# A change to a kernel

A Trainium2 kernel in Tile for eight cores. Each change is traced through the code before it is run; then its result is given, and at the end why.

## The inputs

From the reference program:

~~~python
D_MODEL = 1024
BATCH = 1
SEQ = 512
DEPTH = 1
ATTN_HEADS = 8
HEAD_DIM = 64
ATTN_WIDTH = ATTN_HEADS * HEAD_DIM
LRU_WIDTH = D_MODEL - ATTN_WIDTH
LRU_BLOCKS = 8
LRU_BLOCK_DIM = LRU_WIDTH // LRU_BLOCKS
MIX_WIDTH = ATTN_WIDTH + LRU_WIDTH
IN_WIDTH = 4 * ATTN_WIDTH + 2 * LRU_WIDTH
MOBA_BLOCK = 256
MOBA_TOPK = 3
QUERY_CHUNK = 8
CONV_WIDTH = 4
LRU_C = 8.0
ROPE_THETA = 10000.0
EPS = 1e-6
kernel_name = "hymba_moba_rglru_block"
_drawn_inputs = setup_float32
def setup_float32(seed: int = 0) -> dict:
    key = jax.random.key(0)
    ks = jax.random.split(key, 20)
    f32 = jnp.float32
    nrm = lambda k, shape, s: jax.random.normal(k, shape, f32) * s
    u = jax.random.uniform(ks[13], (DEPTH, LRU_WIDTH), f32, 0.9, 0.999)
    a0 = u ** (1.0 / LRU_C)
    lru_lambda = jnp.log(a0) - jnp.log1p(-a0)
    return {
        "x": nrm(ks[0], (BATCH, SEQ, D_MODEL), 1.0),
        "c": nrm(ks[1], (BATCH, D_MODEL), 1.0),
        "w_mod": nrm(ks[2], (DEPTH, D_MODEL, 3 * D_MODEL), 0.5 * D_MODEL ** -0.5),
        "b_mod": nrm(ks[3], (DEPTH, 3 * D_MODEL), 0.01),
        "norm_gain": 1.0 + nrm(ks[4], (DEPTH, D_MODEL), 0.02),
        "w_in": nrm(ks[5], (DEPTH, D_MODEL, IN_WIDTH), D_MODEL ** -0.5),
        "conv_w": nrm(ks[6], (DEPTH, CONV_WIDTH, LRU_WIDTH), CONV_WIDTH ** -0.5),
        "conv_b": nrm(ks[7], (DEPTH, LRU_WIDTH), 0.01),
        "w_rgate": nrm(ks[8], (DEPTH, LRU_BLOCKS, LRU_BLOCK_DIM, LRU_BLOCK_DIM), LRU_BLOCK_DIM ** -0.5),
        "b_rgate": nrm(ks[9], (DEPTH, LRU_BLOCKS, LRU_BLOCK_DIM), 0.01),
        "w_igate": nrm(ks[10], (DEPTH, LRU_BLOCKS, LRU_BLOCK_DIM, LRU_BLOCK_DIM), LRU_BLOCK_DIM ** -0.5),
        "b_igate": nrm(ks[11], (DEPTH, LRU_BLOCKS, LRU_BLOCK_DIM), 0.01),
        "lru_lambda": lru_lambda,
        "attn_out_gain": 1.0 + nrm(ks[14], (DEPTH, ATTN_WIDTH), 0.02),
        "lru_out_gain": 1.0 + nrm(ks[15], (DEPTH, LRU_WIDTH), 0.02),
        "w_out": nrm(ks[16], (DEPTH, MIX_WIDTH, D_MODEL), MIX_WIDTH ** -0.5),
        "final_gain": 1.0 + nrm(ks[17], (D_MODEL,), 0.02),
    }
def setup_float32(seed=0):
    import zlib
    import numpy as np
    out = dict(_drawn_inputs(seed))
    spreads = {}
    factors = {'b_mod': 6.109,
     'norm_gain': 8.0,
     'conv_b': 8.0,
     'w_rgate': 2.699,
     'b_rgate': 64.0,
     'b_igate': 64.0,
     'attn_out_gain': 34.192,
     'lru_out_gain': 32.214,
     'final_gain': 8.583}
    for name, (base, spread) in spreads.items():
        noise = np.random.default_rng([zlib.crc32(name.encode()), seed]).standard_normal(out[name].shape)
        drawn = base * np.exp(spread * noise) if base else spread * noise
        out[name] = __import__('jax').numpy.asarray(drawn.astype(out[name].dtype))
    for name, factor in factors.items():
        out[name] = (out[name] * factor).astype(out[name].dtype)
    return out
def setup_inputs():
    return {k: jnp.asarray(v).astype(jnp.bfloat16) for k, v in setup_float32(0).items()}
~~~

## The kernel

This version passes the check below. Lines that stand in the diff are not repeated here, as marked.

~~~python
# ... lines 1 to 3 stand in the diff
B = mybir.dt.bfloat16
H = mybir.dt.float16
# ... lines 6 to 11 stand in the diff
    return {
        "conv_w": (None, None, ALL),
        "conv_b": (None, ALL),
        "w_rgate": (None, ALL, None, None),
        "b_rgate": (None, ALL, None),
        "w_igate": (None, ALL, None, None),
        "b_igate": (None, ALL, None),
        "lru_lambda": (None, ALL),
        "attn_out_gain": (None, ALL),
        "lru_out_gain": (None, ALL),
    }
# ... lines 23 to 84 stand in the diff
            sp.dma_start(out=xres[h * 64:(h + 1) * 64, :], in_=ins["x"][0, bass.ds(pid * 64, 64), h * 512:(h + 1) * 512])
            sp.dma_start(out=fgb[h * 64:(h + 1) * 64, :], in_=ins["final_gain"][None, h * 512:(h + 1) * 512].to_broadcast([64, 512]))
        wo = T("wo", [128, 8, 1024], B)
        for r in range(0, 8, 2):
            for h in range(2):
                sp.dma_start(
                    out=wo[h * 64:(h + 1) * 64, r:r + 2, :],
                    in_=ins["w_out"][0, h * 512 + r * 64:h * 512 + (r + 2) * 64, :].rearrange("(r p) c -> p r c", p=64),
                )
# ... lines 94 to 340 stand in the diff
        z1 = T("z1", [128, 512], F)
        z2 = T("z2", [128, 512], F)
# ... lines 343 to 355 stand in the diff
        with tc.collective(replica_groups=GROUPS, shared_outs=[big[:]], sems=1, stream="out") as cc:
            cc.remote_dma_broadcast_einops(big[:], o[:], remote_sem=cc.sems[0], repeat="R p f -> S p R f")
            cc.wait_inc(cc.sems[0], 16, acquire=[big[:]])
        ov = out[0].rearrange("(r t) (h c) -> h t r c", r=8, h=2)
        sp.dma_start(out=ov[0], in_=big[0:64])
        s.dma_start(out=ov[1], in_=big[64:128])
~~~

## The check

Each version is built for the chip and then run in the instruction-level simulator with its race detector on. The run must end, and the outputs must be finite and agree with the reference within bounds. A version can fail by a data race, a semaphore race, a deadlock, NaN or inf, wrong values, a read of memory that it has not written, or a refusal by the build. The simulator fills memory that was never written with NaN and refuses most reads of bytes that still belong to an earlier tile. Tile gives a tile its slot at its first write; tiles of one tag take their slots in the order in which the code first writes them, while other ready work may be reordered; a deadlock over slots is found when the kernel is built.

## Change 1, to the kernel above

~~~diff
--- before.py
+++ after.py
@@ -1,3 +1,4 @@
+import math
 import numpy as np
 from concourse import mybir, bass
 F = mybir.dt.float32
@@ -6,6 +7,7 @@
 A = mybir.AluOpType
 AF = mybir.ActivationFunctionType
 AX = mybir.AxisListType
+ET = mybir.EngineType
 ALL = ("core_a", "core_b", "hbm")
 GROUPS = [list(range(8))]
 def input_shard_spec():
@@ -23,62 +25,52 @@
 def rope_table():
     pos = np.arange(512, dtype=np.float32)
     inv = 10000.0 ** (-np.arange(0, 64, 2, dtype=np.float32) / 64)
-    ang = pos[:, None] * inv[None, :].astype(np.float32)
+    ang = (pos[:, None] * inv[None, :].astype(np.float32)).T
     c, s = np.cos(ang), np.sin(ang)
-    t = np.stack([np.concatenate([c, c], 1), np.concatenate([s, -s], 1)], 1)
-    return np.ascontiguousarray(t.reshape(4, 128, 2, 64).transpose(1, 0, 2, 3).reshape(128, 512)).astype(np.float16)
+    t = np.stack([np.concatenate([c, c, c, c]), np.concatenate([s, -s, s, -s])], 1)
+    return np.ascontiguousarray(t.reshape(128, 1024)).astype(np.float16)
 def kernel(tc, ins, outs):
     nc = tc.nc
     v, s, g, t, sp = nc.vector, nc.scalar, nc.gpsimd, nc.tensor, nc.sync
     out = outs[0]
-    pid = nc.partition_id()
     with (
         tc.sbuf_pool(name="sb", bufs=1) as pool,
-        tc.tile_pool(name="ps", bufs=2, space=bass.MemoryType.PSUM) as pp,
+        tc.tile_pool(name="ps", bufs=8, space=bass.MemoryType.PSUM) as pp,
+        tc.manual_schedule(engines={ET.PE, ET.Activation, ET.DVE, ET.Pool, ET.SP}),
     ):
         def T(name, shape, dt):
             return pool.tile(shape, dt, name=name)
-        def P(tag, shape, dt=F):
-            return pp.tile(shape, dt, name=tag, tag=tag)
-        sm = T("sm", [40, 128], B)
-        g.dma_start(out=sm[0:8, :], in_=ins["c"][0].rearrange("(k p) -> k p", p=128))
-        g.dma_start(out=sm[8:16, :], in_=ins["norm_gain"][0].rearrange("(k p) -> k p", p=128))
-        g.dma_start(out=sm[16:40, :], in_=ins["b_mod"][0].rearrange("(k p) -> k p", p=128))
+        def P(name, shape, dt=F):
+            return pp.tile(shape, dt, name=name, tag="b")
+        x = [T(f"x{j}", [128, 1024], B) for j in range(4)]
+        sm = T("sm", [32, 128], B)
+        prm = T("prm", [10, 64], B)
+        s.dma_start(out=sm[0:8, :], in_=ins["c"][0].rearrange("(k p) -> k p", p=128))
+        s.dma_start(out=prm[8:9, :], in_=ins["lru_lambda"][:, :])
+        for j in range(4):
+            sp.dma_start(out=x[j][:], in_=ins["x"][0, j * 128:(j + 1) * 128, :])
+        pid = sp.partition_id()
         wm = T("wm", [128, 8, 256], B)
         sp.dma_start(out=wm[:], in_=ins["w_mod"][0, :, bass.ds(pid * 256, 256)].rearrange("(k p) c -> p k c", p=128))
-        x = [T(f"x{j}", [128, 1024], B) for j in range(4)]
-        for j in range(4):
-            sp.dma_start(out=x[j][:], in_=ins["x"][0, j * 128:(j + 1) * 128, :])
-        wraw = {}
-        rope = T("rope", [128, 4, 2, 64], H)
+        wg1 = T("wxv", [128, 8, 2, 64], B)
+        wg2 = T("wqk", [128, 8, 2, 64], B)
+        wg3 = T("wzz", [128, 8, 2, 64], B)
+        rope = T("rope", [128, 2, 512], H)
         rt = nc.inline_tensor(rope_table())
-        for name, g0 in (("lz", 4), ("qk", 0), ("vz", 2)):
-            w = T("w" + name, [128, 8, 2, 64], B)
-            for i in range(2):
-                sp.dma_start(
-                    out=w[:, :, i, :],
-                    in_=ins["w_in"][0, :, bass.ds(pid * 64 + (g0 + i) * 512, 64)].rearrange("(k p) c -> p k c", p=128),
-                )
-            wraw[name] = w
-            if name == "lz":
-                sp.dma_start(out=rope[:].rearrange("p a b c -> p (a b c)"), in_=rt[:])
-        lp = T("lp", [128, 16], B)
-        wg = T("wg", [64, 2, 64], B)
-        s.dma_start(out=wg[:, 0, :], in_=ins["w_rgate"][0, 0])
-        s.dma_start(out=wg[:, 1, :], in_=ins["w_igate"][0, 0])
-        s.dma_start(out=lp[0:64, 0:4], in_=ins["conv_w"][0].rearrange("k c -> c k"))
-        s.dma_start(out=lp[0:64, 4:5], in_=ins["conv_b"].rearrange("a c -> c a"))
-        s.dma_start(out=lp[64:128, 4:5], in_=ins["conv_b"].rearrange("a c -> c a"))
-        s.dma_start(out=lp[0:64, 5:6], in_=ins["b_rgate"][0].rearrange("a c -> c a"))
-        s.dma_start(out=lp[64:128, 5:6], in_=ins["b_igate"][0].rearrange("a c -> c a"))
-        s.dma_start(out=lp[0:64, 6:7], in_=ins["lru_lambda"].rearrange("a c -> c a"))
-        s.dma_start(out=lp[0:64, 7:8], in_=ins["lru_out_gain"].rearrange("a c -> c a"))
-        agb = T("agb", [128, 64], B)
-        s.dma_start(out=agb[:], in_=ins["attn_out_gain"][:, :].to_broadcast([128, 64]))
         wmg = T("wmg", [128, 8, 128], B)
+        def wload(w, i, grp):
+            sp.dma_start(
+                out=w[:, :, i, :],
+                in_=ins["w_in"][0, :, bass.ds(pid * 64 + grp * 512, 64)].rearrange("(k p) c -> p k c", p=128),
+            )
+        wload(wg1, 0, 4)
+        wload(wg1, 1, 2)
+        wload(wg2, 0, 0)
+        wload(wg2, 1, 1)
+        sp.dma_start(out=rope[:].rearrange("p b c -> p (b c)"), in_=rt[:])
+        wload(wg3, 0, 3)
+        wload(wg3, 1, 5)
         sp.dma_start(out=wmg[:], in_=ins["w_mod"][0, :, bass.ds(pid * 128 + 2048, 128)].rearrange("(k p) c -> p k c", p=128))
-        bmg = T("bmg", [128, 128], B)
-        sp.dma_start(out=bmg[:], in_=ins["b_mod"][:, bass.ds(pid * 128 + 2048, 128)].to_broadcast([128, 128]))
         xres = T("xres", [128, 512], B)
         fgb = T("fgb", [128, 512], B)
         for h in range(2):
@@ -94,247 +86,343 @@
         ones = T("ones", [128, 128], B)
         ident = T("ident", [128, 128], B)
         identh = T("identh", [128, 128], H)
+        perm = T("perm", [128, 128], H)
         maskq = T("maskq", [128, 128], B)
         maskk = T("maskk", [128, 128], B)
         zer = T("zer", [128, 128], B)
         istk = T("istk", [128, 64], F)
         sel = T("sel", [128, 128], F)
         pair = T("pair", [128, 128], F)
-        onesf = T("onesf", [128, 128], F)
-        mhalf = T("mhalf", [128, 4], F)
+        eps = T("eps", [128, 1], F)
+        one1 = T("one1", [128, 1], F)
+        lnh = T("lnh", [128, 1], F)
+        NEG = -1.0e30
         v.memset(ones[:], 1.0)
         v.memset(zer[:], 0.0)
-        v.memset(onesf[:], 1.0)
-        v.memset(mhalf[:], -0.5)
-        NEG = -1.0e30
         g.affine_select(ident[:], ones[:], [[-1, 128]], A.is_equal, 0.0, base=0, channel_multiplier=1)
-        v.tensor_copy(identh[:], ident[:])
+        g.dma_start(out=sm[8:16, :], in_=ins["norm_gain"][0].rearrange("(k p) -> k p", p=128))
+        g.dma_start(out=sm[16:32, :], in_=ins["b_mod"][0, 0:2048].rearrange("(k p) -> k p", p=128))
+        bg = T("bg", [8, 128], B)
+        g.dma_start(out=bg[:], in_=ins["b_mod"][0, 2048:3072].rearrange("(k p) -> k p", p=128))
+        g.dma_start(out=prm[0:4, :], in_=ins["conv_w"][0])
+        g.dma_start(out=prm[4:5, :], in_=ins["conv_b"][:, :])
+        g.dma_start(out=prm[5:6, :], in_=ins["b_rgate"][0])
+        g.dma_start(out=prm[6:7, :], in_=ins["b_igate"][0])
+        g.dma_start(out=prm[7:8, :], in_=ins["attn_out_gain"][:, :])
+        g.dma_start(out=prm[9:10, :], in_=ins["lru_out_gain"][:, :])
+        wgb = T("wgb", [128, 2, 128], B)
+        v.memset(eps[:], 1e-6)
+        v.memset(one1[:], 1.0)
+        v.memset(lnh[:], math.log(0.5))
+        v.memset(wgb[:], 0.0)
+        for i, n in enumerate(("w_rgate", "w_igate")):
+            for h in range(2):
+                g.dma_start(out=wgb[h * 64:(h + 1) * 64, i, h * 64:(h + 1) * 64], in_=ins[n][0, 0])
         g.affine_select(maskq[:], zer[:], [[-1, 128]], A.is_ge, NEG, base=0, channel_multiplier=1)
         g.affine_select(maskk[:], zer[:], [[1, 128]], A.is_ge, NEG, base=0, channel_multiplier=-1)
-        v.tensor_tensor(istk[:], ident[:, 0:64], ident[:, 64:128], A.add)
-        v.memset(sel[:], 0.0)
-        v.memset(sel[0:64, 0:64], 1.0)
-        v.memset(sel[64:128, 64:128], 1.0)
-        v.tensor_copy(pair[:, 0:64], istk[:])
-        v.tensor_copy(pair[:, 64:128], istk[:])
-        smt_p = P("tp", [128, 40], B)
-        t.transpose(smt_p[:], sm[:], ident[0:40, 0:40])
-        smt = T("smt", [128, 40], F)
+        v.tensor_copy(identh[:], ident[:])
+        cT_p = P("cT", [128, 8], B)
+        t.transpose(cT_p[:], sm[0:8, :], ident[0:8, 0:8])
+        cf = T("cf", [128, 8], F)
+        v.tensor_copy(cf[:], cT_p[:])
+        cm = T("cm", [128, 8], F)
+        v.tensor_scalar(cm[:], cf[:], -80.0, None, A.max)
+        ce = T("ce", [128, 8], F)
+        s.activation(ce[:], cm[:], AF.Exp, scale=-1.0)
+        cd1 = T("cd1", [128, 8], F)
+        v.tensor_scalar(cd1[:], ce[:], 1.0, None, A.add)
+        cr = T("cr", [128, 8], F)
+        v.reciprocal(cr[:], cd1[:])
+        cact = T("cact", [128, 8], H)
+        v.tensor_tensor(cact[:], cf[:], cr[:], A.mult)
+        xT = T("xT", [128, 8, 512], H)
+        hT = T("hT", [128, 8, 512], H)
+        ssA = T("ssA", [128, 4], F)
+        ssB = T("ssB", [128, 4], F)
+        bB = T("bB", [128, 4], F)
+        lx = T("lx", [128, 4], F)
+        rstd = T("rstd", [128, 4], F)
+        junkA = T("junkA", [128, 512], B)
+        junkB = T("junkB", [128, 512], B)
+        tps = {}
+        def sq(j):
+            c = slice(j, j + 1)
+            s.activation(junkA[:], x[j][:, 0:512], AF.Square, accum_out=ssA[:, c])
+            v.scalar_tensor_tensor(junkB[:], x[j][:, 512:1024], 1.0, x[j][:, 512:1024], A.mult, A.mult, accum_out=ssB[:, c])
+            v.tensor_scalar(bB[:, c], ssB[:, c], 1.0 / 1024, 1e-6, A.mult, A.add)
+        def xt(j):
+            c = slice(j, j + 1)
+            s.activation(lx[:, c], ssA[:, c], AF.Ln, scale=1.0 / 1024, bias=bB[:, c])
+            s.activation(rstd[:, c], lx[:, c], AF.Exp, scale=-0.5)
+            dg = T(f"dg{j}", [128, 128], H)
+            v.tensor_scalar(dg[:], ident[:], rstd[:, c], None, A.mult)
+            for h in range(2):
+                tps[j, h] = P(f"xp{j}{h}", [128, 4, 128])
+                for k in range(4):
+                    kk = h * 4 + k
+                    t.matmul(tps[j, h][:, k, :], x[j][:, kk * 128:(kk + 1) * 128], dg[:], start=(k == 0), stop=(k == 3), skip_group_check=True)
+        def xe(j):
+            v.tensor_copy(xT[:, 0:4, j * 128:(j + 1) * 128], tps[j, 0][:])
+            s.copy(xT[:, 4:8, j * 128:(j + 1) * 128], tps[j, 1][:])
+        sq(0)
+        xt(0)
+        sq(1)
+        xe(0)
+        xt(1)
+        sq(2)
+        smt_p = P("smtp", [128, 32], B)
+        t.transpose(smt_p[:], sm[:], ident[0:32, 0:32])
+        smt = T("smt", [128, 32], F)
         v.tensor_copy(smt[:], smt_p[:])
-        cth = T("cth", [128, 8], F)
-        chalf = T("chalf", [128, 8], F)
-        cact = T("cact", [128, 8], H)
-        s.activation(cth[:], smt[:, 0:8], AF.Tanh, scale=0.5)
-        v.tensor_scalar(chalf[:], smt[:, 0:8], 0.5, None, A.mult)
-        v.scalar_tensor_tensor(cact[:], cth[:], 1.0, chalf[:], A.add, A.mult)
-        mod_p = P("mi", [128, 2])
+        pm_p = P("pmp", [128, 10])
+        t.matmul(pm_p[:], prm[:, None, :].to_broadcast([10, 2, 64]), ident[0:10, 0:10], start=True, stop=True)
+        pm = T("pm", [128, 10], F)
+        v.tensor_copy(pm[:], pm_p[:])
+        xe(1)
+        xt(2)
+        sq(3)
+        xe(2)
+        xt(3)
+        lam = pm[:, 8:9]
+        lab = T("lab", [128, 1], F)
+        lex = T("lex", [128, 1], F)
+        lln = T("lln", [128, 1], F)
+        lmx = T("lmx", [128, 1], F)
+        spl = T("spl", [128, 1], F)
+        c4 = T("c4", [128, 1], F)
+        c4n = T("c4n", [128, 1], F)
+        c8n = T("c8n", [128, 1], F)
+        v.scalar_tensor_tensor(lab[:], lam, -1.0, lam, A.mult, A.max)
+        s.activation(lex[:], lab[:], AF.Exp, scale=-1.0)
+        s.activation(lln[:], lex[:], AF.Ln, bias=one1[:])
+        v.tensor_scalar(lmx[:], lam, -1.0, 0.0, A.mult, A.max)
+        mod_p = P("modp", [128, 2])
         for m in range(2):
             for k in range(8):
-                t.matmul(mod_p[:, m:m + 1], wm[:, k, m * 128:(m + 1) * 128], cact[:, k:k + 1], start=(k == 0), stop=(k == 7))
+                t.matmul(mod_p[:, m:m + 1], wm[:, k, m * 128:(m + 1) * 128], cact[:, k:k + 1], start=(k == 0), stop=(k == 7), skip_group_check=True)
         mod = T("mod", [128, 2], F)
         v.tensor_copy(mod[:], mod_p[:])
         modx = T("modx", [128, 8, 2], F)
         with tc.collective(replica_groups=GROUPS, shared_outs=[modx[:]], sems=1, stream="mod") as cc:
-            inc = cc.remote_dma_broadcast_einops(modx[:], mod[:], remote_sem=cc.sems[0], repeat="R p f -> S p R f")
+            cc.remote_dma_broadcast_einops(modx[:], mod[:], remote_sem=cc.sems[0], repeat="R p f -> S p R f")
             cc.wait_inc(cc.sems[0], 16, acquire=[modx[:]])
+        xe(3)
+        v.tensor_tensor(spl[:], lln[:], lmx[:], A.add)
+        v.tensor_scalar(c4[:], spl[:], 4.0, None, A.mult)
+        v.tensor_scalar(c4n[:], spl[:], -4.0, None, A.mult)
+        v.tensor_scalar(c8n[:], spl[:], -8.0, None, A.mult)
+        hb = T("hb", [128, 2], F)
+        v.tensor_scalar(hb[:], pm[:, 5:7], 0.5, None, A.mult)
+        ag5 = T("ag5", [128, 1], F)
+        lg5 = T("lg5", [128, 1], F)
+        v.tensor_scalar(ag5[:], pm[:, 7:8], 0.5, None, A.mult)
+        v.tensor_scalar(lg5[:], pm[:, 9:10], 0.5, None, A.mult)
+        cd = T("cd", [64, 4, 64], B)
+        for k in range(4):
+            v.tensor_scalar(cd[:, k, :], ident[0:64, 0:64], pm[0:64, k:k + 1], None, A.mult)
         mm = T("mm", [128, 16], F)
         v.tensor_tensor(mm[:], modx[:].rearrange("p r f -> p (r f)"), smt[:, 16:32], A.add)
-        shb = T("shb", [128, 8], B)
         G = T("G", [128, 8], F)
         v.scalar_tensor_tensor(G[:], mm[:, 8:16], 1.0, smt[:, 8:16], A.add, A.mult)
-        v.tensor_copy(shb[:], mm[:, 0:8])
-        xT = [T(f"xT{j}", [128, 8, 128], B) for j in range(4)]
-        ssx = T("ssx", [128, 4], F)
-        junk = T("junk", [128, 1024], B)
+        for k in range(8):
+            if k in (3, 7):
+                s.activation(hT[:, k, :], xT[:, k, :], AF.Identity, scale=G[:, k:k + 1], bias=mm[:, k:k + 1])
+            else:
+                v.tensor_scalar(hT[:, k, :], xT[:, k, :], G[:, k:k + 1], mm[:, k:k + 1], A.mult, A.add)
+        def proj(name, w, ks=range(8), p=None):
+            p = p or P(name, [128, 512])
+            wf = w[:].rearrange("p k a b -> p k (a b)")
+            for k in ks:
+                t.matmul(p[:], wf[:, k, :], hT[:, k, :], start=(k == 0), stop=(k == 7))
+            return p
+        xv = proj("xv", wg1)
+        xl = T("xl", [64, 515], B)
+        v.memset(xl[:, 0:3], 0.0)
+        s.copy(xl[:, 3:515], xv[0:64, :])
+        vT = T("vT", [64, 512], B)
+        s.copy(vT[:], xv[64:128, :])
+        pv = perm[:].rearrange("p (a b c) -> p a b c", a=2, b=2)
+        iv = ident[:].rearrange("p (a b c) -> p a b c", a=2, b=2)
+        for b in range(2):
+            v.tensor_copy(pv[:, :, b, :], iv[:, :, 1 - b, :])
+        qk = proj("qk", wg2, range(0, 4))
+        cp = P("cp", [128, 256])
+        for k in range(4):
+            for h in range(2):
+                t.matmul(cp[h * 64:(h + 1) * 64, :], cd[:, k, :], xl[:, k + 256 * h:k + 256 * h + 256], start=(k == 0), stop=(k == 3), skip_group_check=True)
+        proj("qk", wg2, range(4, 8), qk)
+        xc = T("xc", [128, 256], B)
+        s.activation(xc[:], cp[:], AF.Identity, bias=pm[:, 4:5])
+        gp = P("gp", [128, 2, 256])
+        for i in range(2):
+            t.matmul(gp[:, i, :], wgb[:, i, :], xc[:], start=(i == 0), stop=(i == 1), skip_group_check=True)
+        mA = T("mA", [128, 512], H)
+        mB = T("mB", [128, 512], H)
+        v.tensor_tensor(mA[:], qk[:], rope[:, 0, :], A.mult)
+        v.tensor_tensor(mB[:], qk[:], rope[:, 1, :], A.mult)
+        th = T("th", [128, 2, 256], F)
+        s.activation(th[:, 0, :], gp[:, 0, :], AF.Tanh, scale=0.5, bias=hb[:, 0:1])
+        s.activation(th[:, 1, :], gp[:, 1, :], AF.Tanh, scale=0.5, bias=hb[:, 1:2])
+        aa = T("aa", [128, 256], F)
+        a2 = T("a2", [128, 256], F)
+        tt = T("tt", [128, 256], F)
+        s.activation(tt[:], th[:, 0, :], AF.Tanh, scale=c4[:], bias=c4[:])
+        s.activation(a2[:], th[:, 0, :], AF.Exp, scale=c8n[:], bias=c8n[:])
+        zz = proj("zz", wg3, range(0, 4))
+        qkr = P("qkr", [128, 512])
+        t.matmul(qkr[:], identh[:], mA[:], start=True, stop=False)
+        t.matmul(qkr[:], perm[:], mB[:], start=False, stop=True)
+        qT = T("qT", [64, 512], H)
+        kT = T("kT", [64, 512], H)
+        s.copy(qT[:], qkr[0:64, :])
+        v.tensor_copy(kT[:], qkr[64:128, :])
+        proj("zz", wg3, range(4, 8), zz)
+        gx = T("gx", [128, 256], B)
+        ww = T("ww", [128, 256], F)
+        v.scalar_tensor_tensor(gx[:], th[:, 1, :], 1.0, xc[:], A.add, A.mult)
+        v.scalar_tensor_tensor(ww[:], a2[:], 1.0, tt[:], A.add, A.mult)
+        s.activation(aa[:], th[:, 0, :], AF.Exp, scale=c4n[:], bias=c4n[:])
+        thz = T("thz", [128, 512], F)
+        sz = T("sz", [128, 512], B)
+        s.activation(thz[:], zz[:], AF.Tanh, scale=0.5)
+        lw = T("lw", [128, 256], F)
+        nn = T("nn", [128, 256], B)
+        s.activation(lw[:], ww[:], AF.Ln)
+        s.activation(nn[:], lw[:], AF.Exp, scale=0.5, bias=lnh[:])
+        vt_p = P("vtp", [128, 4, 64], B)
         for j in range(4):
-            tp = P("tp", [128, 8, 128], B)
-            for k in range(8):
-                t.transpose(tp[:, k, :], x[j][:, k * 128:(k + 1) * 128], ident[:])
-            if j % 2 == 0:
-                v.tensor_copy(xT[j][:], tp[:])
-            else:
-                s.copy(xT[j][:], tp[:])
-            s.activation(junk[:], x[j][:], AF.Square, accum_out=ssx[:, j:j + 1])
-        msx = T("msx", [128, 4], F)
-        rstd = T("rstd", [128, 4], F)
-        v.tensor_scalar(msx[:], ssx[:], 1.0 / 1024, 1e-6, A.mult, A.add)
-        g.tensor_tensor(rstd[:], msx[:], mhalf[:], A.pow)
-        vz = T("vz", [128, 4, 129], B)
-        v.memset(vz[:, :, 0:1], 1.0)
-        lz = T("lz", [128, 4, 128], B)
-        qkf = T("qkf", [128, 4, 128], F)
-        qkT = T("qkT", [64, 2, 512], H)
-        dst = {"lz": lambda j: lz[:, j, :], "qk": lambda j: qkf[:, j, :], "vz": lambda j: vz[:, j, 1:129]}
-        for name in ("lz", "qk", "vz"):
-            w = wraw[name][:].rearrange("p k a b -> p k (a b)")
-            ws = T("ws" + name, [128, 8, 128], H)
-            for k in range(8):
-                v.tensor_scalar(ws[:, k, :], w[:, k, :], G[:, k:k + 1], None, A.mult)
-            bp = P("mi", [128, 128])
-            for k in range(8):
-                t.matmul(bp[:], shb[:, k:k + 1].to_broadcast([128, 128]), w[:, k, :], start=(k == 0), stop=(k == 7))
-            bb = T("bb" + name, [128, 128], F)
-            s.copy(bb[:], bp[:])
-            for j in range(4):
-                pj = P("pj", [128, 128])
-                for k in range(8):
-                    t.matmul(pj[:], xT[j][:, k, :], ws[:, k, :], start=(k == 0), stop=(k == 7))
-                v.scalar_tensor_tensor(dst[name](j), pj[:], rstd[:, j:j + 1], bb[:], A.mult, A.add)
-                if name == "qk":
-                    e = g if j < 2 else v
-                    m = T(f"rm{j}", [128, 2, 2, 64], F)
-                    qr = T(f"qr{j}", [128, 2, 64], H)
-                    e.tensor_tensor(
-                        m[:],
-                        qkf[:, j, :].rearrange("p (a c) -> p a c", a=2)[:, None, :, :].to_broadcast([128, 2, 2, 64]),
-                        rope[:, j, :, None, :].to_broadcast([128, 2, 2, 64]),
-                        A.mult,
-                    )
-                    e.tensor_tensor(qr[:, :, 0:32], m[:, 0, :, 0:32], m[:, 1, :, 32:64], A.add)
-                    e.tensor_tensor(qr[:, :, 32:64], m[:, 0, :, 32:64], m[:, 1, :, 0:32], A.add)
-                    tp = P("tp", [64, 2, 128], H)
-                    for i in range(2):
-                        t.transpose(tp[:, i, :], qr[:, i, :], identh[:])
-                    s.copy(qkT[:, :, j * 128:(j + 1) * 128], tp[:])
-            if name == "lz":
-                spl = T("spl", [64, 1], F)
-                c4 = T("c4", [64, 1], F)
-                c4n = T("c4n", [64, 1], F)
-                s.activation(spl[:], lp[0:64, 6:7], AF.Softplus, scale=-1.0)
-                v.tensor_scalar(c4[:], spl[:], 4.0, None, A.mult)
-                v.tensor_scalar(c4n[:], spl[:], -4.0, None, A.mult)
-                lpf = T("lpf", [128, 8], F)
-                v.tensor_copy(lpf[0:64, :], lp[0:64, 0:8])
-                v.tensor_copy(lpf[64:128, 4:6], lp[64:128, 4:6])
-                hb = T("hb", [128, 1], F)
-                v.tensor_scalar(hb[:], lpf[:, 5:6], 0.5, None, A.mult)
-                g5 = T("g5", [64, 1], F)
-                v.tensor_scalar(g5[:], lpf[0:64, 7:8], 0.5, None, A.mult)
-                cd = T("cd", [64, 4, 128], B)
-                for k in range(4):
-                    for h in range(2):
-                        v.tensor_scalar(cd[:, k, h * 64:(h + 1) * 64], ident[0:64, 0:64], lpf[0:64, k:k + 1], None, A.mult)
-                lzT = P("tp", [128, 512], B)
-                for j in range(4):
-                    t.transpose(lzT[:, j * 128:(j + 1) * 128], lz[:, j, :], ident[:])
-                xl = T("xl", [64, 515], B)
-                v.memset(xl[:, 0:3], 0.0)
-                s.copy(xl[:, 3:515], lzT[0:64, :])
-                thz = T("thz", [128, 512], F)
-                szl = T("szl", [64, 512], B)
-                s.activation(thz[64:128, :], lzT[64:128, :], AF.Tanh, scale=0.5)
-                v.scalar_tensor_tensor(szl[:], thz[64:128, :], 1.0, lzT[64:128, :], A.add, A.mult)
-                cp = P("mi", [128, 512])
-                for k in range(4):
-                    t.matmul(cp[:], cd[:, k, :], xl[:, k:k + 512], start=(k == 0), stop=(k == 3))
-                xc = T("xc", [128, 512], B)
-                s.activation(xc[:], cp[:], AF.Identity, bias=lpf[:, 4:5])
-                gp = P("mi", [128, 512])
-                t.matmul(gp[:], wg[:].rearrange("p a b -> p (a b)"), xc[0:64, :], start=True, stop=True)
-                th = T("th", [128, 512], F)
-                s.activation(th[:], gp[:], AF.Tanh, scale=0.5, bias=hb[:])
-                aa = T("aa", [64, 512], F)
-                s.activation(aa[:], th[0:64, :], AF.Exp, scale=c4n[:], bias=c4n[:])
-                tt = T("tt", [64, 512], F)
-                s.activation(tt[:], th[0:64, :], AF.Tanh, scale=c4[:], bias=c4[:])
-                a2 = T("a2", [64, 512], F)
-                g.tensor_tensor(a2[:], aa[:], aa[:], A.mult)
-                gx = T("gx", [64, 512], B)
-                v.scalar_tensor_tensor(gx[:], th[64:128, :], 1.0, xc[64:128, :], A.add, A.mult)
-                ww = T("ww", [64, 512], F)
-                v.scalar_tensor_tensor(ww[:], a2[:], 1.0, tt[:], A.add, A.mult)
-                nn = T("nn", [64, 512], B)
-                s.activation(nn[:], ww[:], AF.Sqrt, scale=0.25)
-                u = T("u", [64, 512], B)
-                v.tensor_tensor(u[:], nn[:], gx[:], A.mult)
-                hh = T("hh", [64, 512], F)
-                v.tensor_tensor_scan(hh[:], aa[:], u[:], 0.0, A.mult, A.add)
-                mixf = T("mixf", [128, 8, 33], F)
-                mix = mixf[:].bitcast(B)
-                v.scalar_tensor_tensor(
-                    mix[64:128, :, 0:64],
-                    hh[:].rearrange("p (a b) -> p a b", a=8), g5[:], szl[:].rearrange("p (a b) -> p a b", a=8), A.mult, A.mult)
-                hsq = T("hsq", [64, 512], B)
-                s.activation(hsq[:], hh[:], AF.Square)
-                ssl = P("mi", [128, 4])
-                for j in range(4):
-                    t.matmul(ssl[:, j:j + 1], hsq[:, j * 128:(j + 1) * 128], ones[0:64, 0:1], start=True, stop=True)
-                mixs = mixf[:].rearrange("p (j e) c -> p j e c", e=2)[:, :, :, 32]
-                for e in range(2):
-                    v.tensor_copy(mixs[64:128, :, e], ssl[e * 64:(e + 1) * 64, :])
-        ag5 = T("ag5", [128, 64], F)
-        v.tensor_scalar(ag5[:], agb[:], 0.5, None, A.mult)
-        ssa = T("ssa", [128, 4], F)
-        for j in range(4):
+            t.transpose(vt_p[:, j, :], vT[:, j * 128:(j + 1) * 128], ident[0:64, 0:64])
+        v1 = T("v1", [128, 4, 128], B)
+        g.memset(v1[:, :, 64:128], 1.0)
+        v.tensor_copy(v1[:, :, 0:64], vt_p[:])
+        Ss, STs, PTs, Ds = {}, {}, {}, {}
+        def smm(j):
             n = (j + 1) * 128
-            S = P("s", [128, n])
-            t.matmul(S[:], qkT[:, 0, j * 128:n], qkT[:, 1, 0:n], start=True, stop=False)
+            S = Ss[j] = P(f"S{j}", [128, n])
+            t.matmul(S[:], qT[:, j * 128:n], kT[:, 0:n], start=True, stop=False)
             t.matmul(S[:, j * 128:n], ident[:], maskq[:], start=False, stop=True)
+        def dmx(j):
             mx = T(f"mx{j}", [128, 1], F)
-            v.reduce_max(mx[:], S[:], AX.X)
-            D = T(f"D{j}", [128, 128], B)
-            v.tensor_scalar(D[:], ident[:], mx[:], -1.0, A.mult, A.mult)
-            ST = P("s", [128, j + 1, 128])
+            v.reduce_max(mx[:], Ss[j][:], AX.X)
+            Ds[j] = T(f"D{j}", [128, 128], B)
+            v.tensor_scalar(Ds[j][:], ident[:], mx[:], -1.0, A.mult, A.mult)
+        def stmm(j):
+            n = (j + 1) * 128
+            ST = STs[j] = P(f"ST{j}", [128, j + 1, 128])
             for i in range(j + 1):
-                t.matmul(ST[:, i, :], qkT[:, 1, i * 128:(i + 1) * 128], qkT[:, 0, j * 128:n], start=(i == 0), stop=False, skip_group_check=True)
+                t.matmul(ST[:, i, :], kT[:, i * 128:(i + 1) * 128], qT[:, j * 128:n], start=(i == 0), stop=False, skip_group_check=True)
             t.matmul(ST[:, j, :], ident[:], maskk[:], start=False, stop=False, skip_group_check=True)
-            t.matmul(ST[:], ones[:], D[:, None, :].to_broadcast([128, j + 1, 128]), start=False, stop=True, skip_group_check=True)
-            PT = T(f"PT{j}", [128, j + 1, 128], B)
-            s.activation(PT[:], ST[:], AF.Exp, scale=0.125)
-            zt = T(f"zt{j}", [128, 64], F)
-            zg = T(f"zg{j}", [128, 64], F)
-            sz = T(f"sz{j}", [128, 64], F)
-            s.activation(zt[:], vz[:, j, 65:129], AF.Tanh, scale=0.5)
-            g.tensor_tensor(zg[:], vz[:, j, 65:129], ag5[:], A.mult)
-            v.scalar_tensor_tensor(sz[:], zt[:], 1.0, zg[:], A.add, A.mult)
-            O = P("pj", [128, 65])
+        def stm(j):
+            t.matmul(STs[j][:], ones[:], Ds[j][:, None, :].to_broadcast([128, j + 1, 128]), start=False, stop=True, skip_group_check=True)
+        def ex(j):
+            PTs[j] = T(f"PT{j}", [128, j + 1, 128], B)
+            s.activation(PTs[j][:], STs[j][:], AF.Exp, scale=0.125)
+        OT = P("OT", [128, 512])
+        def omm(j):
             for i in range(j + 1):
-                t.matmul(O[:], PT[:, i, :], vz[:, i, 0:65], start=(i == 0), stop=(i == j))
-            rl = T(f"rl{j}", [128, 1], F)
-            v.reciprocal(rl[:], O[:, 0:1])
-            aj = T(f"aj{j}", [128, 64], B)
-            v.scalar_tensor_tensor(aj[:], O[:, 1:65], rl[:], sz[:], A.mult, A.mult)
-            oj = T(f"oj{j}", [128, 64], B)
-            s.activation(oj[:], O[:, 1:65], AF.Square, scale=rl[:], accum_out=ssa[:, j:j + 1])
-            aT = P("tp", [64, 128], B)
-            t.transpose(aT[:], aj[:], ident[:])
-            v.tensor_copy(mix[0:64, 2 * j:2 * j + 2, 0:64], aT[:].rearrange("p (a b) -> p a b", a=2))
-        for e in range(2):
-            v.tensor_copy(mixs[0:64, :, e], ssa[e * 64:(e + 1) * 64, :])
-        gp2 = P("mi", [128, 128])
-        for k in range(8):
-            t.matmul(gp2[:], cact[:, k:k + 1].to_broadcast([128, 128]), wmg[:, k, :], start=(k == 0), stop=(k == 7))
-        gs = T("gs", [128, 128], B)
-        v.tensor_tensor(gs[:], gp2[:], bmg[:], A.add)
-        gx8 = T("gx8", [128, 8, 128], B)
-        with tc.collective(replica_groups=GROUPS, shared_outs=[gx8[:]], sems=1, stream="gate") as cc:
-            cc.remote_dma_broadcast_einops(gx8[:], gs[:], remote_sem=cc.sems[0], repeat="R p f -> S p R f")
-            cc.wait_inc(cc.sems[0], 16, acquire=[gx8[:]])
-        gbc = T("gbc", [128, 512], B)
-        for h in range(2):
-            g.tensor_copy(gbc[h * 64:(h + 1) * 64, :].rearrange("p (r c) -> p r c", r=4), gx8[h * 64:(h + 1) * 64, h * 4:h * 4 + 4, :])
+                t.matmul(OT[:, j * 128:(j + 1) * 128], v1[:, i, :], PTs[j][:, i, :], start=(i == 0), stop=(i == j), skip_group_check=True)
+        mixf = T("mixf", [128, 8, 33], F)
+        mix = mixf[:].bitcast(B)
+        rec = T("rec", [64, 512], F)
+        at = T("at", [64, 512], F)
+        sqm = T("sqm", [128, 512], B)
+        ssp = P("ssp", [128, 8])
+        u = T("u", [128, 256], B)
+        hh = T("hh", [128, 512], F)
+        def fin(e):
+            c = slice(e * 256, e * 256 + 256)
+            v.reciprocal(rec[:, c], OT[64:128, c])
+            v.tensor_tensor(at[:, c], OT[0:64, c], rec[:, c], A.mult)
+            s.activation(sqm[0:64, c], at[:, c], AF.Square)
+            v.scalar_tensor_tensor(mix[0:64, e * 4:e * 4 + 4, 0:64], at[:, c].rearrange("p (a b) -> p a b", a=4), ag5[0:64, :],
+                                   sz[0:64, c].rearrange("p (a b) -> p a b", a=4), A.mult, A.mult)
+            for d in range(e * 4, e * 4 + 4):
+                t.matmul(ssp[0:64, d:d + 1], sqm[0:64, d * 64:(d + 1) * 64], ones[0:64, 0:1], start=True, stop=True, skip_group_check=True)
+        def scan(e):
+            c = slice(e * 256, e * 256 + 256)
+            p = slice(e * 64, e * 64 + 64)
+            v.tensor_tensor_scan(hh[64:128, c], aa[p, :], u[p, :], 0.0 if e == 0 else hh[64:128, 255:256], A.mult, A.add)
+        smm(3)
+        smm(2)
+        stmm(3)
+        dmx(3)
+        stm(3)
+        v.tensor_tensor(u[:], nn[:], gx[:], A.mult)
+        dmx(2)
+        ex(3)
+        stmm(2)
+        stm(2)
+        smm(1)
+        smm(0)
+        scan(0)
+        dmx(1)
+        omm(3)
+        ex(2)
+        stmm(1)
+        stm(1)
+        dmx(0)
+        ex(1)
+        omm(2)
+        stmm(0)
+        stm(0)
+        ex(0)
+        scan(1)
+        omm(1)
+        v.scalar_tensor_tensor(sz[:], thz[:], 1.0, zz[:], A.add, A.mult)
+        fin(1)
+        omm(0)
+        s.activation(sqm[64:128, :], hh[64:128, :], AF.Square)
+        v.scalar_tensor_tensor(mix[64:128, :, 0:64], hh[64:128, :].rearrange("p (a b) -> p a b", a=8), lg5[64:128, :],
+                               sz[64:128, :].rearrange("p (a b) -> p a b", a=8), A.mult, A.mult)
+        for d in range(8):
+            t.matmul(ssp[64:128, d:d + 1], sqm[64:128, d * 64:(d + 1) * 64], ones[64:128, 0:1], start=True, stop=True, skip_group_check=True)
+        fin(0)
+        v.tensor_copy(mixf[:, :, 32], ssp[:])
         mrf = T("mrf", [128, 8, 33], F)
         mr = mrf[:].bitcast(B)
         with tc.collective(replica_groups=GROUPS, shared_outs=[mrf[:]], sems=1, stream="mix") as cc:
             cc.remote_dma_broadcast_einops(mrf[:], mixf[:], remote_sem=cc.sems[0], rearrange="R p S f -> S p R f")
             cc.wait_inc(cc.sems[0], 16, acquire=[mrf[:]])
+        gt_p = P("gtp", [128, 1])
+        for k in range(8):
+            t.matmul(gt_p[:], wmg[:, k, :], cact[:, k:k + 1], start=(k == 0), stop=(k == 7))
+        gsb = T("gsb", [128, 1], F)
+        v.tensor_copy(gsb[:], gt_p[:])
+        gx8 = T("gx8", [128, 8, 1], F)
+        with tc.collective(replica_groups=GROUPS, shared_outs=[gx8[:]], sems=1, stream="gate") as cc:
+            cc.remote_dma_broadcast_einops(gx8[:], gsb[:], remote_sem=cc.sems[0], repeat="R p f -> S p R f")
+            cc.wait_inc(cc.sems[0], 16, acquire=[gx8[:]])
+        bgT_p = P("bgT", [128, 8], B)
+        t.transpose(bgT_p[:], bg[:], ident[0:8, 0:8])
+        gcol = T("gcol", [128, 8], H)
+        v.tensor_tensor(gcol[:], gx8[:, :, 0], bgT_p[:], A.add)
+        gb_p = P("gbp", [128, 4, 128])
+        for q in range(4):
+            for h in range(2):
+                t.matmul(gb_p[h * 64:(h + 1) * 64, q, :], gcol[:, h * 4 + q:h * 4 + q + 1].to_broadcast([128, 64]), identh[:], start=(q == 0), stop=(q == 3), skip_group_check=True)
+        gbc = T("gbc", [128, 512], H)
+        s.copy(gbc[:].rearrange("p (a b) -> p a b", a=4), gb_p[:])
+        g.tensor_tensor(istk[:], ident[:, 0:64], ident[:, 64:128], A.add)
+        g.memset(sel[:], 0.0)
+        g.memset(sel[0:64, 0:64], 1.0)
+        g.memset(sel[64:128, 64:128], 1.0)
+        g.tensor_copy(pair[:, 0:64], istk[:])
+        g.tensor_copy(pair[:, 64:128], istk[:])
         st = T("st", [128, 1], F)
         v.tensor_reduce(st[:], mrf[:, :, 32], AX.X, A.add)
         rs = T("rs", [128, 1], F)
         rs2 = T("rs2", [128, 1], F)
-        eps = T("eps", [128, 1], F)
-        v.memset(eps[:], 1e-6)
-        s.activation(rs[:], st[:], AF.Sqrt, scale=1.0 / 512, bias=eps[:])
-        v.reciprocal(rs2[:], rs[:])
+        s.activation(rs[:], st[:], AF.Ln, scale=1.0 / 512, bias=eps[:])
+        s.activation(rs2[:], rs[:], AF.Exp, scale=-0.5)
         D2 = T("D2", [128, 64], F)
         v.tensor_scalar(D2[:], istk[:], rs2[:], None, A.mult)
-        bcp = P("mi", [128, 64])
+        bcp = P("bcp", [128, 64])
         t.matmul(bcp[:], sel[:], D2[:], start=True, stop=True)
         bc = T("bc", [128, 64], B)
         v.tensor_copy(bc[:], bcp[:])
         ms = T("ms", [128, 8, 64], B)
         v.tensor_tensor(ms[:], mr[:, :, 0:64], bc[:, None, :].to_broadcast([128, 8, 64]), A.mult)
-        Y = P("s", [128, 512])
+        Y = P("Y", [128, 512])
         for r in range(8):
             for h in range(2):
                 t.matmul(Y[h * 64:(h + 1) * 64, :], ms[:, r, :], wo[:, r, h * 512:(h + 1) * 512], start=(r == 0), stop=(r == 7), skip_group_check=True)
@@ -343,13 +431,13 @@
         v.tensor_tensor(z1[:], Y[:], gbc[:], A.mult)
         v.tensor_tensor(z2[:], z1[:], xres[:], A.add)
         fss = T("fss", [128, 1], F)
-        s.activation(junk[:, 0:512], z2[:], AF.Square, accum_out=fss[:])
-        fp = P("mi", [128, 1])
+        s.activation(junkA[:], z2[:], AF.Square, accum_out=fss[:])
+        fp = P("fp", [128, 1])
         t.matmul(fp[:], pair[:], fss[:], start=True, stop=True)
         fr = T("fr", [128, 1], F)
         fr2 = T("fr2", [128, 1], F)
-        s.activation(fr[:], fp[:], AF.Sqrt, scale=1.0 / 1024, bias=eps[:])
-        v.reciprocal(fr2[:], fr[:])
+        s.activation(fr[:], fp[:], AF.Ln, scale=1.0 / 1024, bias=eps[:])
+        s.activation(fr2[:], fr[:], AF.Exp, scale=-0.5)
         o = T("o", [128, 512], B)
         v.scalar_tensor_tensor(o[:], z2[:], fr2[:], fgb[:], A.mult, A.mult)
         big = T("big", [128, 8, 512], B)
~~~

### Trace

1. Hunks in order.
 - Header: adds `math` and `ET`.
 - Rope table: now dimension-major, [128, 2, 512].
 - Pools: PSUM becomes one tag "b" with 8 slots, under `tc.manual_schedule`. `pid` comes from `sp` only.
 - Loads: `sm` shrinks to 32 rows; `prm` [10, 64], `bg`, `wgb` and `wg1..3` are new.
 - Norm: `sq/xt/xe` fold `rstd` into a diagonal matmul; `hT` holds the modulated input.
 - Projections, conv and gates: channel-major, with time halves stacked on partitions for conv and gates.
 - `nn`: from Ln and Exp instead of Sqrt.
 - Attention: transposed output `OT`, `ssp` for sums of squares.
 - Gate: column form, exchanged after "mix".
 - Later norms: Ln/Exp.

2. Is every row of `prm` and `sm` written? `prm` gets 0:4, 4, 5, 6, 7, 8 and 9, all ten. `sm` gets 0:8, 8:16 and 16:32. `smt[:, 16:32]` holds `b_mod` rows 0 to 15, and `modx` flattens to column 2r+f, so the rows agree. `bg` holds the last 1024. All uses of `pid` in the printed lines are `sp.dma_start`.

3. Do the PSUM slots deadlock? First writes run, up to ssp, cT, xp00, xp01, xp10, xp11, smtp, pmp, xp20, xp21, xp30, xp31, modp, xv, qk, cp, gp, zz, qkr, vtp, S3, S2, ST3, ST2, S1, S0, OT, ST1, ST0, ssp. `zz` is the long-lived one: `v.scalar_tensor_tensor(sz[:], thz[:], 1.0, zz[:], ...)` comes after `scan(1)`. Strict rotation would give S0 the slot of `zz`, and `dmx(0)` precedes the `sz` read on VectorE, which would be a cycle. Slots are taken from a free pool, though. In code order at S0 the live tiles are zz, ST3, ST2, S1 and S0, with S3 and S2 already read by `dmx(3)` and `dmx(2)`. Five of eight, so a freed slot exists.

4. Norm and transpose. `bB` = ssB/1024 + 1e-6 and Ln takes ssA/1024 + bB, so `rstd` is right. `xp{j}{h}` is 4·128·4 = 2048 bytes, one bank. k=0 starts and clears the bank's bits; k=1..3 find clear bits and overwrite, as the Trainium skill describes for groups on disjoint columns. The value is x transposed times the diagonal.

5. Projections. `wg1` yields group 4 on partitions 0-63 and group 2 on 64-127; `wg3` yields 3 and 5. These match the old `lz` and `vz` groups. The `qk` group stays open while `cp` is written, in another bank. Rope: for d<32 the permuted `mB` gives q[d+32]·(-s), and for d≥32 q[d-32]·s, as before.

6. Conv and gates. `xl[:, k + 256 * h:k + 256 * h + 256]` reaches 3+256+256 = 515, the tile's width. The two h halves write quadrants 0-1 and 2-3, so their starts clear different regions. `wgb` is zeroed and then gets two diagonal blocks for each gate. `gp` is 2048 bytes; i=1 overwrites on cleared bits.

7. `nn`: can `s.activation(lw[:], ww[:], AF.Ln)` see zero? `ww` is `(a2 + 1) * tt`, with `tt` = tanh(c4·th + c4) and `th[:, 0, :]` = tanh(0.5·logit).
 Size of the logits: `norm_gain` is about 8 after its factor, so hT has a spread near 8. `w_in` keeps it (1/32 over 1024 inputs), and four taps of spread 1/2 keep it again. `w_rgate` has spread 2.699/8 = 0.337 over 64 inputs, so the logit spread is about 0.337·8·8 ≈ 21.
 In fp32 tanh rounds to exactly -1 past about -9, that is for logits below -18, roughly a fifth of the elements. For th = -1, c4·(-1) + c4 is exactly 0 (the affine is one fused step), so tt = 0, a2 = exp(0) = 1 and ww = 2·0 = 0.
 Ln(0) is -inf, written to `lw`. No clamp stands between `ww` and Ln, whereas `cm` has one for its Exp. The old line took `AF.Sqrt` of the same zero and gave 0.

8. Does the infinity reach an output? `s.activation(nn[:], lw[:], AF.Exp, scale=0.5, bias=lnh[:])` takes -inf to 0, which the Trainium skill gives for exp. So `nn` = 0, `u` = 0, the correct value. The infinity lives in `lw` only, a value on the way. The Trainium skill does not say what Ln gives for a zero argument.

9. Scan: `scan(0)` reads partitions 0-63 and writes hh[64:128, 0:256]; `scan(1)` reads 64-127 and seeds from hh[64:128, 255:256], written by `scan(0)`. `aa`, `u` and the seed start at the same quadrant in trip 1.

10. Attention. `v1` columns 64:128 are ones, so OT rows 64-127 hold the softmax sums. omm(3), (2), (1), (0) each finish before the next start clears bits, so no open sum is lost. `fin(1)` reads columns 256-511 before omm(0) writes 0-127; same bank, different engines, which the dependency tracking serializes within a tensor.

11. `ssp`: `ssp[0:64, d]` uses row tile 0 (`sqm[0:64]`) and `ssp[64:128, d]` uses row tile 64, both in one bank. The eight lower matmuls and the four of `fin(0)` are neighbours on TensorE, with only queue order between them. Vendor wording quoted by the Trainium skill forbids different row tiles in one bank at once; the measured error concerns one bank × quadrant. Here the quadrants differ (0-1 against 2-3), and `fin(0)` also waits for a later ScalarE Square. Possible, not certain.

12. Mix layout: `mix` takes token d·64+b at [d, b], and `mixf[:, :, 32]` gets `ssp` column d, the same placement as the old `mixs` copies. All 33 words of each row are written on all partitions.

13. Gate: `gcol[p, r]` is the gate for column r·128+p. `gb_p` row half h, q gives column h·512+q·128+n, matching `gbc`. The q=0 starts lie in separate quadrants for each h. Pool work on `istk`, `sel` and `pair` is all in SBUF. "mix" and "gate" come in the same order on every core. The Ln arguments in the later norms carry `eps`, so they stay positive.

14. Weighing. Layouts, slots and accumulation close. The row-tile sharing in `ssp` lies in different quadrants. The zero into Ln comes earlier, on every schedule, since saturated gates are plentiful with these factors. The forecast is an infinity in `lw`; the doubt is whether an infinity that Exp turns back to a correct 0 is counted, and what Ln gives at zero.

Verdict before the run: it produces NaN or inf (chance of passing: 36 in 100).

### Result

The version was refused by the build.

~~~text
AssertionError: matmul: the stationary operand (lhsT) lowers to [[64, 10], [0, 2], [1, 64]], which must be a [K, M] pattern with exactly one free dimension (got 3 dims including the partition dim); slice or rearrange lhsT so its free dims merge (the compiler back end: "RHS AP can only have one free dimension")
~~~

## Trying a fix

The build refuses the stationary operand of one matmul. The pattern [[64, 10], [0, 2], [1, 64]] is `prm[:, None, :].to_broadcast([10, 2, 64])`, the second argument of the `pm_p` matmul that the change adds: ten partitions with a row of 64, a repeat of step 0 and count 2, and 64 elements. A step of 0 does not merge with the run of 64, so two free dimensions remain where one is allowed. The repair has to put the ten parameters of each channel on partitions 0-63 and again on 64-127. Two matmuls with the plain `prm[:]`, one per output half, do that without another tile, as `cp` already does. The other broadcast stationary operand, `gcol[:, ...].to_broadcast([128, 64])`, has one free dimension, and `Ds[j]` is broadcast as the moving operand, so neither needs a change.

~~~diff
--- before.py
+++ after.py
@@ -176,5 +176,6 @@
         v.tensor_copy(smt[:], smt_p[:])
         pm_p = P("pmp", [128, 10])
-        t.matmul(pm_p[:], prm[:, None, :].to_broadcast([10, 2, 64]), ident[0:10, 0:10], start=True, stop=True)
+        for h in range(2):
+            t.matmul(pm_p[h * 64:(h + 1) * 64, :], prm[:], ident[0:10, 0:10], start=True, stop=True)
         pm = T("pm", [128, 10], F)
         v.tensor_copy(pm[:], pm_p[:])
~~~

`prm[:]` has one free dimension of 64, and each matmul fills its own 64 partitions and 10 columns, so all of `pm_p` is written before `pm` is copied. The two starts clear different quadrants, and both matmuls read the same partitions. The risk lies in what the refusal hid: the Ln of an exact zero in `ww`, the slot order under the manual schedule, and the row tiles that share the bank of `ssp`. Chance of passing: 62 in 100.

The patched version produced NaN or inf.

~~~text
concourse.bass_interp.WorkerFailure: Worker process crashed during simulation: 1 (exit code 1), 2 (exit code 1), 3 (exit code 1), 4 (exit code 1), 5 (exit code 1), 6 (exit code 1), 7 (exit code 1), 8 (exit code 1)
Worker 1 raised bass_rust.NonfiniteError: dt.float32@ww_429_set:[[256, 128], [1, 256]]_acted has 7854 nonfinite elements, 23.968505859375%
(The other workers' errors are in this exception's `raised`, and on stderr.)
~~~

### A second try, on top of the first

The first cause was right and its patch holds: the build passes, and a second fault that the refusal hid now shows. Step 7 of the trace found it. The message names worker 1 and 7854 nonfinite elements in an activation over `ww`, [128, 256]; that is 23.97% of 32768, near the step's estimate of a fifth. Saturated `th` of -1 makes `tt` and `ww` exactly 0 there, and the new `AF.Ln` has no finite value at 0. Step 8's later return to 0 does not help, since `lw` itself is tested. The repair must keep the argument positive. A floor of 1e-18 on `ww` before Ln does so: an fp32 step of `th` near -1, about 6e-8, times `c4` keeps nonzero values near 1e-11 or above. The other Ln calls already add a positive bias.

~~~diff
--- before.py
+++ after.py
@@ -283,4 +283,5 @@
         v.scalar_tensor_tensor(gx[:], th[:, 1, :], 1.0, xc[:], A.add, A.mult)
         v.scalar_tensor_tensor(ww[:], a2[:], 1.0, tt[:], A.add, A.mult)
+        v.tensor_scalar(ww[:], ww[:], 1e-18, None, A.max)
         s.activation(aa[:], th[:, 0, :], AF.Exp, scale=c4n[:], bias=c4n[:])
         thz = T("thz", [128, 512], F)
~~~

Ln now sees at least 1e-18 and gives about -41.4, and Exp with scale 0.5 and the bias ln 0.5 gives 5e-10, which leaves `u` effectively zero. The added step works in place on one VectorE tile and takes no PSUM slot. The run stopped before attention, so the transposed output, the scan across partition halves, the `ssp` bank and the reordered exchanges remain untested; those are the main risk. Chance of passing: 68 in 100.

The patched version passed the check.

The run confirms both patches together: the build accepts the two `prm[:]` matmuls, and with the floor the check passes; the patched version was not run on a chip. Both cure their faults and give up no part of the change. A floor on `tt` would also serve. The forecast's "The run stopped before attention" is not shown: the score matmuls of `smm` do not wait for the Ln, and the message orders no engines.

## Why change 1 failed

Two free dimensions of a stationary operand, each of more than one element, merge only where the outer step equals the inner step times the inner count, and a repeat of a longer axis never does. The limit of one free dimension comes from the build's message. The removed code loaded the parameters other than `attn_out_gain` channel by channel into `lp`, so it needed no such repeat.

The second rule is that the check tests each activation's result, on the way to an output or not. `AF.Sqrt` had protected the zero before.

On a chip. The build refuses this version, so no program exists and nothing reaches a chip.

The trace in hindsight. Step 2 is where the line fell through: it counted the ten rows of `prm` and never took up the matmul that reads them. No later step quoted that matmul's operands; their legality was assumed. The removed code, which broadcast stationary operands only from a single column, as in `shb[:, k:k + 1].to_broadcast([128, 128])`, showed how the new form differed.

Step 7's zero in `ww` and its share of the elements were borne out once the build accepted the kernel, and the doubt of step 14 is settled: an infinity that a later Exp turns back to 0 is counted. The verdict of NaN or inf named the second fault; step 14 weighed it without the build refusal that precedes every value.

Step 3 miscounted: in code order `ex(3)` reads ST3 before `smm(0)`, so at S0 the live tiles are zz, ST2, S1 and S0, four of eight and not five; its conclusion that a freed slot exists is unchanged.

The row tiles of step 11 also stand in the patched version, which passed the simulator; that settles nothing about a chip.

To carry over. When a change feeds a matmul's stationary operand through an inserted axis and `to_broadcast`, write out its [step, count] pairs and check that the free dimensions merge into one; a step-0 axis outside a longer axis does not. When Ln and Exp replace Sqrt, keep the argument above zero, since the infinity counts even if Exp turns it back to 0.
